# A change to a kernel

A Trainium2 kernel in raw Bass. Each change is traced through the code before it is run; then its result is given, and at the end why.

## The inputs

From the reference program:

~~~python
D_MODEL = 1024
BATCH = 1
SEQ = 512
DEPTH = 1
DEC_BATCH = 8
DEC_SEQ = 4
PAST_LEN = 256
PAGE_SIZE = 128
PLE_DIM = 256
D_FF = 2816
GLA_HEADS = 4
GLA_DK = 64
GLA_DV = 128
GLA_RANK = 16
GLA_GATE_TEMP = 16.0
GLA_CHUNK = 64
SB_HEADS = 8
SB_DH = 64
SB_QBLOCK = 128
SB_BIAS_INIT = -8.0
EPS = 1e-6
GLA_QK_W = GLA_HEADS * GLA_DK
GLA_V_W = GLA_HEADS * GLA_DV
SB_W = SB_HEADS * SB_DH
MIX_WIDTH = GLA_V_W + SB_W
IN_SIZES = (GLA_QK_W, GLA_QK_W, GLA_V_W, GLA_V_W, GLA_RANK, SB_W, SB_W, SB_W)
IN_WIDTH = 2 * GLA_QK_W + 2 * GLA_V_W + GLA_RANK + 3 * SB_W
kernel_name = 'hymba_gla_stickbreak_macaron_decoder_step'
_drawn_inputs = setup_inputs
def setup_inputs(seed: int = 0) -> dict:
    key = jax.random.key(seed)
    ks = jax.random.split(key, 40)
    n_pages = PAST_LEN // PAGE_SIZE
    used = DEC_BATCH * n_pages
    n_pool = used + used // 4
    def nrm(k, shape, scale=1.0):
        return jax.random.normal(k, shape, jnp.float32) * scale
    def gain(k, n):
        return 1.0 + nrm(k, (DEPTH, n), 0.05)
    page_table = jax.random.permutation(ks[0], n_pool)[:used].reshape(DEC_BATCH, n_pages).astype(jnp.int32)
    return {
        'x_prompt': nrm(ks[1], (BATCH, SEQ, D_MODEL)),
        'x_sample': nrm(ks[2], (DEC_BATCH, DEC_SEQ, D_MODEL)),
        'cache_sb_k': nrm(ks[3], (DEPTH, n_pool, PAGE_SIZE, SB_HEADS, SB_DH)),
        'cache_sb_v': nrm(ks[4], (DEPTH, n_pool, PAGE_SIZE, SB_HEADS, SB_DH)),
        'state_gla': nrm(ks[5], (DEPTH, DEC_BATCH, GLA_HEADS, GLA_DK, GLA_DV)),
        'page_table': page_table,
        'p_prompt': nrm(ks[6], (DEPTH, BATCH, SEQ, PLE_DIM)),
        'p_sample': nrm(ks[7], (DEPTH, DEC_BATCH, DEC_SEQ, PLE_DIM)),
        'f1_pre': gain(ks[8], D_MODEL),
        'f1_in': nrm(ks[9], (DEPTH, D_MODEL, 2 * D_FF), D_MODEL ** -0.5),
        'f1_out': nrm(ks[10], (DEPTH, D_FF, D_MODEL), D_FF ** -0.5),
        'f1_post': gain(ks[11], D_MODEL),
        'mix_pre': gain(ks[12], D_MODEL),
        'w_in': nrm(ks[13], (DEPTH, D_MODEL, IN_WIDTH), D_MODEL ** -0.5),
        'gate_w': nrm(ks[14], (DEPTH, GLA_RANK, GLA_QK_W), GLA_RANK ** -0.5),
        'gate_b': nrm(ks[15], (DEPTH, GLA_QK_W), 0.1),
        'gla_norm': gain(ks[16], GLA_DV),
        'sb_norm': gain(ks[17], SB_DH),
        'sb_bias': SB_BIAS_INIT + nrm(ks[28], (DEPTH, SB_HEADS), 0.1),
        'w_out': nrm(ks[18], (DEPTH, MIX_WIDTH, D_MODEL), MIX_WIDTH ** -0.5),
        'mix_post': gain(ks[19], D_MODEL),
        'f2_pre': gain(ks[20], D_MODEL),
        'f2_in': nrm(ks[21], (DEPTH, D_MODEL, 2 * D_FF), D_MODEL ** -0.5),
        'f2_out': nrm(ks[22], (DEPTH, D_FF, D_MODEL), D_FF ** -0.5),
        'f2_post': gain(ks[23], D_MODEL),
        'ple_pre': gain(ks[24], D_MODEL),
        'ple_w_gate': nrm(ks[25], (DEPTH, D_MODEL, D_MODEL), D_MODEL ** -0.5),
        'ple_w_up': nrm(ks[26], (DEPTH, PLE_DIM, D_MODEL), PLE_DIM ** -0.5),
        'ple_post': gain(ks[27], D_MODEL),
    }
def setup_inputs(seed=0):
    import zlib
    import numpy as np
    out = dict(_drawn_inputs(seed))
    spreads = {}
    factors = {'gla_norm': 3.476,
     'sb_bias': 8.0,
     'f2_pre': 2.957,
     'f2_post': 4.226,
     'ple_pre': 19.1,
     'ple_post': 3.482}
    for name, (base, spread) in spreads.items():
        noise = np.random.default_rng([zlib.crc32(name.encode()), seed]).standard_normal(out[name].shape)
        drawn = base * np.exp(spread * noise) if base else spread * noise
        out[name] = __import__('jax').numpy.asarray(drawn.astype(out[name].dtype))
    for name, factor in factors.items():
        out[name] = (out[name] * factor).astype(out[name].dtype)
    return out
~~~

## The kernel

This version passes the check below. Parts that the changes do not touch are left out, as marked.

~~~python
from contextlib import ExitStack
import concourse.bass as bass
from concourse import mybir
F32 = mybir.dt.float32
F32R = mybir.dt.float32r
I32 = mybir.dt.int32
U32 = mybir.dt.uint32
ALU = mybir.AluOpType
ACT = mybir.ActivationFunctionType
P = 128
D_MODEL = 1024
SEQ = 512
DEC_BATCH = 8
DEC_SEQ = 4
N_SAMPLE = DEC_BATCH * DEC_SEQ
T = SEQ + N_SAMPLE
HALF = T // 2
KD = D_MODEL // P
D_FF = 2816
N_PAGES = 2
PLE_DIM = 256
GLA_HEADS, GLA_DK, GLA_DV, GLA_RANK = 4, 64, 128, 16
SB_HEADS, SB_DH = 8, 64
# ... lines 24 to 28 left out
SLOT = 8 * 256
LEVELS = 7
CH = 128
N_CH = SEQ // CH
# ... lines 33 to 35 left out
GQ, GK, GG, SQ, SK, SV, GV = 0, 2, 4, 8, 12, 16, 20
# ... lines 37 to 49 left out
    pairs = (end - first) // 2
# ... lines 51 to 60 left out
    at, w, t = {}, 0, 0
# ... lines 62 to 70 left out
        at[name] = (w, t)
# ... lines 72 to 74 left out
def flat(ap):
    return ap.rearrange("p a t -> p (a t)")
def build(nc, a, o):
    at = plan()
# ... lines 79 to 88 left out
    with ctx:
# ... lines 90 to 93 left out
        PS = ctx.enter_context(nc.psum_tensor("PS", [P, 8, 512], F32))
        x = sb("x", [P, KD, 2, HALF])
        y = sb("y", [P, KD, 2, HALF])
        raw = sb("raw", [P, 2, SLOT])
        with nc.sbuf_tensor("w_hi", [P, 2, SLOT], F32R) as w_hi, nc.sbuf_tensor("w_lo", [P, 2, SLOT], F32R) as w_lo:
            pass
        hold_w = sb("hold_w", [P, 2, 2, SLOT])
# ... lines 101 to 104 left out
        neg_diag = sb("neg_diag", [P, P])
# ... lines 106 to 111 left out
        bias = sb("bias", [P, SB_HEADS])
# ... lines 113 to 116 left out
        rstd = sb("rstd", [P, 2, 2, HALF])
        work = sb("work", [P, 2, T])
        glr = sb("glr", [GLA_RANK, 2, HALF])
        with nc.sbuf_tensor("p_hi", [P, 2, T], F32R) as p_hi, nc.sbuf_tensor("p_lo", [P, 2, T], F32R) as p_lo:
            pass
        extra = sb("extra", [P, 3 * 1280])
        with nc.sbuf_tensor("a_hi", [P, KD, T], F32R) as a_hi, nc.sbuf_tensor("a_lo", [P, KD, T], F32R) as a_lo:
            pass
        with ExitStack() as s:
            k_nat = sb("k_nat", [P, N_CH, 512], F32, s)
            v_nat = sb("v_nat", [P, N_CH, 512], F32, s)
# ... lines 128 to 133 left out
        with nc.sbuf_tensor("h_hi", [P, G_MAX, T], F32R) as h_hi, nc.sbuf_tensor("h_lo", [P, G_MAX, T], F32R) as h_lo:
            pass
        with nc.sbuf_tensor("proj", [P, 24, 2, HALF], F32) as proj:
            pass
        with nc.sbuf_tensor("p_raw", [P, 2, T], F32) as p_raw, nc.sbuf_tensor("e", [P, KD, 2, HALF], F32) as e:
            pass
        hold_h = sb("hold_h", [P, 2 * G_MAX * T])
        def scratch(owner, at_, shape):
            n = 1
            for s_ in shape[1:]:
                n *= s_
            v = owner[0:shape[0], at_:at_ + n]
            if len(shape) == 3:
                return v.rearrange("p (a b) -> p a b", a=shape[1])
            if len(shape) == 4:
                return v.rearrange("p (a b c) -> p a b c", a=shape[1], b=shape[2])
            return v
        work_flat = work[:].rearrange("p a t -> p (a t)")
        gs = scratch(work_flat, 0, [P, 2, HALF])
# ... lines 153 to 169 stand in the diff
        z_new = scratch(sq_flat, 768, [N_SAMPLE, 256])
        z_past = scratch(dead, 3840, [P, 512])
        s_past = scratch(extra_flat, 0, [P, 512])
        s_new = scratch(extra_flat, 512, [N_SAMPLE, 256])
        w_past = scratch(y_flat, 0, [P, 512])
        w_new = scratch(y_flat, 512, [N_SAMPLE, 256])
        att = [scratch(spare[0], 1024 * p, [P, 8, P]) for p in range(2)]
        state = [state_0[:], scratch(spare[1], 0, [P, N_CH, P])]
        state_new = [scratch(dead, 1024 * p, [P, DEC_BATCH, P]) for p in range(2)]
        state_old = scratch(dead, 2048, [P, DEC_BATCH, P])
# ... lines 180 to 194 left out
        names = """vec_in x_in0 x_in1 x_in2 x_in3 x_in4 x_in5 x_in6 x_in7 first_hi first_lo table_in page_in0 page_in1 page_in2 page_in3 vpage_in0 vpage_in1 vpage_in2 vpage_in3 vpage_in4 vpage_in5 vpage_in6 vpage_in7 vpage_in8 vpage_in9 vpage_in10 vpage_in11 vpage_in12 vpage_in13 vpage_in14 vpage_in15
            state_in p_in raw_in0 raw_in1 out_done ident_made ones_made masks_made pool_step
            split_hi split_lo psum_full psum_free0 psum_free1 vec_ready bias_ready
            a_hi_ready a_lo_ready sq_ready sq_used sum_ready rstd_ready log_ready
            upd_ready x_ready g_ready silu_ready h_raw h_hi_ready h_lo_ready
            p_hi_ready p_lo_ready glr_ready
            z_full z_out z_masked abs_ready e_ready soft_log sp_ready c_full d_ready w_ready o_full o_out
            setup_new zs_full zs_out n_out
            la_full la_sum la_abs la_log la_soft_ready cum_ready
# ... lines 204 to 210 stand in the diff
        page_in = [sig[f"page_in{n}"] for n in range(4)]
        vpage_in = [sig[f"vpage_in{n}"] for n in range(16)]
        W0 = {n: v[0] for n, v in at.items()}
        T0 = {n: v[1] for n, v in at.items()}
# ... lines 215 to 217 left out
        def banks(quad, first, n):
            return PS[:, 4 * quad + first:4 * quad + first + n, 0:HALF]
        def full(eng, t, quad_free=None):
            eng.wait_ge(sig["psum_full"], t + 1)
        def ticket(st, name):
            base = T0[name]
            if name in ("f1_up0", "f2_up0", "in", "gate") and st.c >= 1:
                base += 1
# ... lines 226 to 231 stand in the diff
        def _(sp):
            def load(w, slot, parts, wait=True):
                if wait:
                    sp.wait_ge(sig["split_lo"], w - 1)
                for dst, src in parts:
                    sp.dma_start(dst, src).then_inc(raw_in[slot], 16)
            def up(name, g0):
                def parts(st, slot):
                    src = a[f"{name}_in"][bass.ds(g0 + st.n, 1)].rearrange("a p n -> p (a n)")
                    return [(raw[:, slot, c * 1024:(c + 1) * 1024], src[:, c * 1024:(c + 1) * 1024]) for c in range(2)]
                return parts
            def down(name, g0, g):
                def parts(st, slot):
                    src = a[f"{name}_out"][bass.ds(st.n, 1)].rearrange("a p n -> p (a n)")
# ... lines 246 to 248 left out
            def packed(src, at_):
                def parts(st, slot):
                    v_ = src[bass.ds(at_(st), 1)].rearrange("a p n -> p (a n)")
                    return [(raw[:, slot, c * 1024:(c + 1) * 1024], v_[:, c * 1024:(c + 1) * 1024]) for c in range(2)]
                return parts
            def stage(name, n, parts, first=0):
                w0 = W0[name]
                steps(sp, first, n, lambda st: load(w0 + st.n, st.parity(w0), parts(st, st.parity(w0))))
            def pages():
                sp.wait_ge(sig["table_in"], 16)
                page_no = [sp.value_load(table[0:1, j:j + 1], min_val=0, max_val=a["cache_sb_k"].shape[0] - 1)
                           for j in range(DEC_BATCH * N_PAGES)]
                def page(dst, cache, j, landed):
                    sp.dma_start(dst, cache[bass.ds(page_no[j], 1)].rearrange("a s n -> s (a n)")).then_inc(landed, 16)
# ... lines 263 to 276 stand in the diff
                sp.dma_start(x_flat[:, k * T:(k + 1) * T], a["x"][:, k, :]).then_inc(sig[f"x_in{k}"], 16)
            first = up("f1", 0)
            load(1, 1, first(Step(1), 1), wait=False)
            stage("f1_up0", GROUPS[0], first, first=2)
            for name in ("f1", "f2"):
# ... lines 282 to 286 left out
                if name == "f1":
                    for s_, (col, _t) in enumerate(W_IN_STEPS):
                        w = W0["in"] + s_
                        load(w, w % 2, packed(a["w_in"], lambda st: s_)(None, w % 2))
                    w = W0["in"] + 12
                    load(w, w % 2, [(raw[:, w % 2, c * 64:(c + 1) * 64], a["w_glr"][:, c * 64:(c + 1) * 64]) for c in range(2)])
                    out_parts = packed(a["w_out"], lambda st: st.n)
                    for n in range(2):
                        w = W0["out"] + n
                        load(w, w % 2, out_parts(Step(n), w % 2))
                    pages()
                    stage("out", 4, out_parts, first=2)
            w = W0["embed"]
            load(w, w % 2, [(raw[:, w % 2, k * D_MODEL:(k + 1) * D_MODEL], a["ple_w_up"][:, k, :]) for k in range(2)])
            stage("gate", 4, packed(a["ple_w_gate"], lambda st: st.n))
            for k in range(KD):
                sp.wait_ge(sig["x_ready"], 8 * 3 + k + 1)
                sp.dma_start(o[0][:, k, :], x[:, k].rearrange("p a t -> p (a t)")).then_inc(sig["out_done"], 16)
            sp.wait_ge(sig["out_done"], 16 * KD)
            sp.wait_ge(sig["k_stored"], 16)
            sp.wait_ge(sig["v_stored"], 16)
            sp.wait_ge(sig["nat_stored"], 16)
            sp.wait_ge(sig["state_stored"], 16 * 2)
            sp.wait_ge(sig["new_stored"], 16 * 2)
        @block.tensor
        def _(pe):
# ... lines 313 to 317 left out
            def weights(w):
                pe.wait_ge(sig["split_lo"], w + 1)
            def dense(quad, slot, tiles, n_k, rhs, ready=None, stride=None, width=P):
                stride = stride or tiles * width
                for k in range(n_k):
                    if ready:
                        ready(k)
                    for c in range(tiles):
                        cols = slice(k * stride + c * width, k * stride + (c + 1) * width)
                        for n, (wt, act) in enumerate(((w_hi, rhs[0]), (w_hi, rhs[1]), (w_lo, rhs[0]))):
                            for half in range(2):
                                last = mm(PS[0:width, 4 * quad + 2 * c + half, 0:HALF], wt[:, slot, cols],
# ... lines 330 to 332 left out
            def sum_norm(j):
# ... lines 334 to 336 left out
                for half in range(2):
                    last = mm(PS[:, 4 * (t % 2) + half, 0:HALF], ones[:], sum_sq[:, half * HALF:(half + 1) * HALF],
# ... lines 339 to 363 left out
            def embed(s_):
# ... lines 365 to 368 left out
                for k in range(2):
                    for c in range(2):
                        for n, (wt, act) in enumerate(((w_hi, p_hi), (w_hi, p_lo), (w_lo, p_hi))):
                            for half in range(2):
                                col = k * D_MODEL + (2 * s_ + c) * P
                                last = mm(PS[:, 4 * (t % 2) + 2 * c + half, 0:HALF], wt[:, slot, col:col + P],
# ... lines 375 to 392 left out
            dense(quad, st.parity(W0["in"]), 1, KD, A, width=GLA_RANK).then_inc(sig["psum_full"], 1)
            for n, tile in enumerate((SV, GV)):
                t = T0["natural"] + n
                open_t(t)
                for c in range(N_CH):
                    for f in range(4):
                        last = nc.tensor.transpose(PS[:, 4 * (t % 2) + c, f * P:(f + 1) * P],
                                                   flat(proj[:, tile + f])[:, c * P:(c + 1) * P], ident[:])
                last.then_inc(sig["psum_full"], 1)
            t = T0["natural"] + 2
            open_t(t)
            for n, tile in enumerate((SV, GV)):
                for f in range(4):
                    last = nc.tensor.transpose(PS[0:N_SAMPLE, 4 * (t % 2) + n, f * P:(f + 1) * P],
                                               flat(proj[:, tile + f])[:, SEQ:T], ident[:])
# ... lines 408 to 433 stand in the diff
                s_ = sb_s[h % 2]
                pe.wait_ge(sig["sp_ready"], h + 1)
                pe.wait_ge(sig["d_ready"], h)
                mm(PS[:, 4, :], tri[:], s_[:, 0:512], start=True, stop=True)
                mm(PS[:, 5, 0:384], tri[:], s_[:, 512:896], start=True, stop=False)
                mm(PS[:, 5, 0:384], ones[:], s_[:, 128:512], start=False, stop=False)
                mm(PS[:, 5, 128:384], ones[:], s_[:, 896:1152], start=False, stop=False)
                mm(PS[:, 5, 256:384], ones[:], s_[:, 1152:1280], start=False, stop=True)
                mm(PS[:, 6, 0:384], tri[:], s_[:, 896:1280], start=True, stop=False)
# ... lines 443 to 475 stand in the diff
                          q_block[:, p].rearrange("p b n -> p (b n)"), start=True, stop=True)
            last.then_inc(sig["zs_full"], 1)
            def gate_logits(p):
                for half in range(2):
                    last = mm(PS[:, 6 + half, 0:HALF], gate_w[:, p * P:(p + 1) * P], glr[:, half], start=True, stop=True)
                last.then_inc(sig["la_full"], 1)
            pe.wait_ge(sig["d_ready"], SB_HEADS)
            pe.wait_ge(sig["zs_out"], 2)
            gate_logits(0)
            pe.wait_ge(sig["sp_ready"], SB_HEADS + 2)
            new = slice(0, N_SAMPLE)
            mm(PS[:, 0, :], tri[:], s_past, start=True, stop=False)
            mm(PS[:, 0, 0:256], ones[:], s_past[:, 256:512], start=False, stop=False)
            mm(PS[:, 0, 0:256], ones[new, :], s_new, start=False, stop=False)
            mm(PS[:, 0, 256:512], ones[new, :], s_new, start=False, stop=True)
            mm(PS[new, 1, 0:256], tri[new, new], s_new, start=True, stop=True).then_inc(sig["c_full"], 1)
# ... lines 492 to 498 stand in the diff
            for j in range(n_pages):
                b, pg = j // N_PAGES, j % N_PAGES
                pe.wait_ge(vpage_in[j], 16)
                for p in range(4):
                    col = p * 64 + b * 8
                    last = mm(PS[:, 2 + p, b * 8:b * 8 + 8], v_page[j][:, p * P:(p + 1) * P],
                              w_past[:, pg * 256 + col:pg * 256 + col + 8], start=False, stop=(j == n_pages - 1))
                last.then_inc(sig["n_out"], 1)
            def keys_turned(p):
# ... lines 508 to 512 left out
                nc.tensor.transpose(PS[0:N_SAMPLE, 7, 0:P], kl[:, SEQ:T], ident[:]).then_inc(sig["klt_full"], 1)
            def level(g):
# ... lines 515 to 522 left out
                if li == 0:
                    q_, k_ = flat(proj[:, GQ + p]), flat(proj[:, GK + p])
# ... lines 525 to 533 left out
                    last = mm(new_[1], k_[rows_[1], SEQ:T], q_[rows_[1], SEQ:T], start=True, stop=True)
                else:
                    m = number(p, li)
                    q_, k_ = q_lev[m % 2], k_lev[m % 2]
                    pe.wait_ge(sig["lev_q"], m)
                    pe.wait_ge(sig["lev_k"], m)
                    for c in range(N_CH):
                        tok, col = slice(c * P, (c + 1) * P), (c % 2) * 256
                        last = mm(PS[:, b0 + c // 2, col:col + 256].rearrange("p (h t) -> p h t", h=2), k_[:, tok],
                                  q_[:, :, tok], start=True, stop=True)
                    if li <= 2:
                        last = mm(PS[0:N_SAMPLE, 4, 0:2 * N_SAMPLE].rearrange("p (h t) -> p h t", h=2), k_[:, SEQ:T],
                                  q_[:, :, SEQ:T], start=True, stop=True)
                last.then_inc(sig["lev_full"], 1)
            def chunk_states(p):
# ... lines 549 to 551 left out
                for hh in range(2):
                    h = 2 * p + hh
                    for c in range(N_CH):
                        last = mm(PS[64 * hh:64 * hh + 64, 5, c * P:(c + 1) * P],
# ... lines 556 to 558 left out
            def sample_states(p, part):
# ... lines 560 to 564 left out
                for n in range(4):
                    last = mm(PS[:, 6 + n // 2, (n % 2) * 256:(n % 2) * 256 + 256], kl_batch[:, 4 * part + n, :],
                              new_nat[:, 2, p * 256:(p + 1) * 256], start=True, stop=True)
                last.then_inc(sig["sn_full"], 1)
            def sample_outs(p):
# ... lines 570 to 576 left out
                for hh in range(2):
                    h = 2 * p + hh
                    last = mm(out[:, :, hh, :], new_nat[:, 2, h * P:(h + 1) * P],
# ... lines 580 to 633 left out
        def _(act):
            fn = nc.scalar.activation
            def split(st, name, t):
                nxt, w0 = Step(st.c + 1, st.i), W0[name]
                slot, width = nxt.parity(w0), widths[w0 + st.c + 1]
                act.wait_ge(raw_in[slot], 32 * (nxt.half(w0) + 1))
                if t is not None:
                    act.wait_ge(sig["psum_full"], t)
                fn(w_hi[:, slot, 0:width], raw[:, slot, 0:width], ACT.Copy).then_inc(sig["split_hi"], 1)
# ... lines 643 to 711 left out
            for c in range(2):
                act.dma_start(raw[:, 0, c * 1024:(c + 1) * 1024], a["f1_in"][0][:, c * 1024:(c + 1) * 1024]).then_inc(
                    raw_in[0], 16)
            act.dma_start(bias[:], a["bias"]).then_inc(sig["vec_in"], 16)
            act.dma_start(gate_w[:], a["gate_w"][0]).then_inc(sig["vec_in"], 16)
            act.wait_ge(sig["vec_in"], 16 * 3)
            for k in range(KD):
                act.wait_ge(sig[f"x_in{k}"], 16)
                input_tile(k, "f1_pre", 0)
                if k == 0:
                    act.wait_ge(raw_in[0], 32)
                    fn(w_hi[:, 0, 0:1024], raw[:, 0, 0:1024], ACT.Copy).then_inc(sig["first_hi"], 1)
                elif k == 1:
                    fn(w_hi[:, 0, 1024:2048], raw[:, 0, 1024:2048], ACT.Copy).then_inc(sig["split_hi"], 1)
# ... lines 726 to 728 left out
            def in_body(st, t, quad, use):
                if st.c == 12:
                    act.wait_ge(psum_free[1 - quad], (t + 1) // 2)
                    fn(proj[:, GG:GG + 4], proj[:, GG:GG + 4], ACT.Silu).then_inc(sig["gg_ready"], 1)
                    nc.scalar.preload_act_table_set("natural_log_exp_and_others")
            stage("in", 13, in_body, after_first=2, table=ACT.Silu)
            for n, dst in ((1, gv_nat),):
                t = T0["natural"] + n
# ... lines 737 to 755 stand in the diff
                act.wait_ge(sig["e_ready"], n + 1)
                fn(s_, s_, ACT.Ln, bias=1.0).then_inc(sig["soft_log"], 1)
# ... lines 758 to 776 stand in the diff
            weight(SB_HEADS + 1, w_new)
            for p in range(2):
                act.wait_ge(sig["la_abs"], p + 1)
                fn(la_soft, la_soft, ACT.Exp, scale=-1.0).then_inc(sig["la_log"], 1)
                act.wait_ge(sig["la_log"], 2 * p + 1)
                fn(la_soft, la_soft, ACT.Ln, bias=1.0).then_inc(sig["la_log"], 1)
            def pair_decays(p):
                act.wait_ge(sig["cum_ready"], 2)
                fn(q_dec[p], cum[:, p, :], ACT.Exp, scale=1.0 / 16).then_inc(sig["eb_ready"], 1)
                fn(decay_last[:, p, 0:N_CH], cum[:, p, CH - 1:SEQ:CH], ACT.Exp, scale=1.0 / 16)
                fn(decay_last[:, p, N_CH:], cum[:, p, SEQ + DEC_SEQ - 1:T:DEC_SEQ], ACT.Exp,
                   scale=1.0 / 16).then_inc(sig["last_ready"], 1)
                act.wait_ge(sig["kl_diff"], p + 1)
                fn(kl, kl, ACT.Exp, scale=1.0 / 16).then_inc(sig["kl_exp"], 1)
            def outputs(p):
                for hh in range(2):
                    h = 2 * p + hh
                    act.wait_ge(sig["og_full"], h + 1)
                    fn(flat(y[:, h])[:, 0:SEQ], PS[:, 5 + hh, :], ACT.Copy).then_inc(sig["og_out"], 1)
            pair_decays(0)
            for p, li in GLA_LEVELS:
                if li:
# ... lines 799 to 801 left out
                    fn(d_, d_, ACT.Exp, scale=1.0 / 16).then_inc(sig["lev_exp"], 1)
# ... lines 803 to 826 left out
            for i in range(KD):
# ... lines 828 to 833 left out
                fn(r, banks(t % 2, 0, 2), ACT.Ln, bias=eps[:],
                   scale=1.0 / (GLA_DV if i < 4 else SB_DH)).then_inc(psum_free[t % 2], 1)
# ... lines 836 to 881 left out
        def _(dve):
            v = nc.vector
            def split(st, name):
                nxt, w0 = Step(st.c + 1, st.i), W0[name]
                slot, width = nxt.parity(w0), widths[w0 + st.c + 1]
                dve.wait_ge(sig["split_hi"], w0 + nxt.n + 1)
                v.tensor_tensor(w_lo[:, slot, 0:width], raw[:, slot, 0:width],
                                w_hi[:, slot, 0:width].bitcast(F32), ALU.subtract).then_inc(sig["split_lo"], 1)
# ... lines 890 to 955 left out
            for k in range(KD):
                input_tile(k, "f1_pre", 0)
                if k == 0:
                    dve.wait_ge(sig["first_hi"], 1)
                    v.tensor_tensor(w_lo[:, 0, 0:1024], raw[:, 0, 0:1024], w_hi[:, 0, 0:1024].bitcast(F32),
                                    ALU.subtract).then_inc(sig["first_lo"], 1)
                elif k == 1:
                    dve.wait_ge(sig["split_hi"], 1)
                    v.tensor_tensor(w_lo[:, 0, 1024:2048], raw[:, 0, 1024:2048], w_hi[:, 0, 1024:2048].bitcast(F32),
                                    ALU.subtract).then_inc(sig["split_lo"], 1)
# ... lines 966 to 969 left out
            def project(st, t, quad, use):
# ... lines 971 to 974 left out
                elif st.c == 0:
                    for c in range(2):
                        ins = v.scalar_tensor_tensor(proj[:, GQ + c], banks(quad, 2 * c, 2), GLA_DK ** -0.5,
                                                     rstd[:, 0], ALU.mult, ALU.mult)
                    ins.then_inc(psum_free[quad], 1)
                else:
                    v.tensor_tensor(proj[:, bass.ds(2 * st.n, 2)],
                                    banks(quad, 0, 4).rearrange("p (c a) t -> p c a t", c=2),
                                    rstd[:, 0:1].broadcast_to([P, 2, 2, HALF]), ALU.mult).then_inc(psum_free[quad], 1)
            stage("in", 13, project, after_first=2)
            for n, dst, src in ((0, v_nat[:], lambda q: PS[:, 4 * q:4 * q + 4, :]),
                                (2, new_nat[:, 1:3], lambda q: PS[0:N_SAMPLE, 4 * q:4 * q + 2, :])):
# ... lines 987 to 998 stand in the diff
                v.scalar_tensor_tensor(sb_s[h % 2], z_, -1.0, z_, ALU.mult, ALU.max).then_inc(sig["abs_ready"], 1)
            def softplus(n, z_, s_):
# ... lines 1001 to 1034 stand in the diff
            v.scalar_tensor_tensor(z_new, PS[new, 7, 0:256], SB_DH ** -0.5, cols[new, :], ALU.mult,
                                   ALU.add).then_inc(sig["zs_out"], 1)
            dve.wait_ge(sig["zs_out"], 2)
            v.tensor_tensor(z_new, z_new, neg_cols.rearrange("p a b c -> p (a b c)"), ALU.add).then_inc(sig["z_masked"], 1)
            v.scalar_tensor_tensor(s_past, z_past, -1.0, z_past, ALU.mult, ALU.max).then_inc(sig["abs_ready"], 1)
            dve.wait_ge(sig["z_masked"], SB_HEADS + 1)
            v.scalar_tensor_tensor(s_new, z_new, -1.0, z_new, ALU.mult, ALU.max).then_inc(sig["abs_ready"], 1)
            softplus(SB_HEADS, z_past, s_past)
            softplus(SB_HEADS + 1, z_new, s_new)
            dve.wait_ge(sig["c_full"], SB_HEADS + 1)
            v.tensor_tensor(w_past, z_past, PS[:, 0, :], ALU.subtract).then_inc(sig["d_ready"], 1)
            v.tensor_tensor(w_new, z_new, PS[new, 1, 0:256], ALU.subtract).then_inc(sig["d_ready"], 1)
            for p in range(2):
                dve.wait_ge(sig["la_full"], p + 1)
                dve.wait_ge(sig["cum_ready"], p)
                v.tensor_scalar(rstd[:, 0], PS[:, 6:8, 0:HALF], vec[:, 64 + p:65 + p], None,
                                ALU.add).then_inc(sig["la_sum"], 1)
# ... lines 1052 to 1054 left out
                v.scalar_tensor_tensor(la_raw, la_raw, 0.0, la_soft, ALU.min, ALU.subtract).then_inc(sig["la_soft_ready"], 1)
# ... lines 1056 to 1062 left out
            for hh in range(2):
                r = slice(64 * hh, 64 * hh + 64)
                dst = y[r, 4:8].rearrange("p k a t -> p k (a t)")[:, :, SEQ:T].rearrange("p k (b t) -> p k b t", t=DEC_SEQ)
                src = PS[r, 2:6, 0:64].rearrange("p k (b h t) -> p k h b t", h=2, t=DEC_SEQ)[:, :, hh]
                ins = v.tensor_copy(dst, src)
# ... lines 1068 to 1081 left out
            def pair_products(p):
# ... lines 1083 to 1089 left out
                for hh in range(2):
                    r = slice(64 * hh, 64 * hh + 64)
                    ins = v.tensor_copy(q_new[p][r, :, hh, :], q_dec[p][r, SEQ:T].rearrange("p (b t) -> p b t", t=DEC_SEQ))
# ... lines 1093 to 1220 left out
            for n in range(4):
# ... lines 1222 to 1228 left out
                for c in range(2):
                    ins = v.tensor_tensor(work[:, c, :].rearrange("p (a t) -> p a t", a=2), banks(quad, 2 * c, 2),
# ... lines 1231 to 1234 left out
                    v.tensor_tensor(flat(y[:, k]), work[:, c, :], flat(e[:, k]), ALU.mult).then_inc(sig["pg_out"], 1)
            boundary(3, 7, "ple_post")
        @block.gpsimd
        def _(pool):
            g = nc.gpsimd
            made = [0]
            def then(ins):
                ins.then_inc(sig["pool_step"], 1)
                made[0] += 1
                pool.wait_ge(sig["pool_step"], made[0])
# ... lines 1245 to 1297 left out
            pool.dma_start(o[2], proj[:, SK:SK + 4].rearrange("p k a t -> p k (a t)")).then_inc(sig["k_stored"], 16)
            t = T0["natural"]
            pool.wait_ge(psum_free[t % 2], t // 2 + 1)
            pool.dma_start(o[3][0, 0].rearrange("(c p) h d -> p c (h d)", p=P), v_nat[:]).then_inc(sig["v_stored"], 16)
# ... lines 1302 to 1316 stand in the diff
                q_ = proj[r, SQ:SQ + 4].rearrange("p k a t -> p k (a t)")[:, :, SEQ:T].rearrange(
                    "p k (b t) -> p k b t", t=DEC_SEQ)
                then(g.tensor_copy(q_block[r].rearrange("p k b (h t) -> p k b h t", h=2)[:, :, :, hh], q_))
                then(g.tensor_copy(neg_cols.rearrange("p k b (h t) -> p k b h t", h=2)[:, :, :, hh],
                                   neg_new[:].unsqueeze(1).broadcast_to([N_SAMPLE, 4, DEC_BATCH, DEC_SEQ])))
            for p in range(4):
                then(g.tensor_copy(bias_cols[:, p].rearrange("p b (h t) -> p b h t", h=2),
# ... lines 1324 to 1336 stand in the diff
                g.memset(q_lev[m % 2], 0.0).then_inc(sig["q_zero"], 1)
            for p, li in GLA_LEVELS:
                if li:
                    m, n_tok = number(p, li), T if li <= 2 else SEQ
# ... lines 1341 to 1344 left out
                    g.tensor_tensor(k_lev[m % 2][:, 0:n_tok], flat(proj[:, GK + p])[:, 0:n_tok],
# ... lines 1346 to 1352 left out
                if li == 6:
                    pool.wait_ge(sig["state_ready"], N_CH * (p + 1))
                    pool.dma_start(state_out[p], state[p][:, N_CH - 1, :]).then_inc(sig["state_stored"], 16)
# ... lines 1356 to 1371 left out
def kernel(**inputs):
# ... lines 1373 to 1381 left out
    def blocks(w, n):
# ... lines 1383 to 1403 left out
    arrays, ins = {}, {}
    for name, v in data.items():
        v = np.ascontiguousarray(v)
        arrays[f"in_{name}"] = v
        ins[name] = nc.dram_tensor(f"in_{name}", v.shape, mybir.dt.from_np(v.dtype), kind="ExternalInput").ap()
# ... lines 1409 to 1417 left out
~~~

## The check

Each version is built for the chip and then run in the instruction-level simulator with its race detector on. The run must end, and the outputs must be finite and agree with the reference within bounds. A version can fail by a data race, a semaphore race, a deadlock, NaN or inf, wrong values, a read of memory that it has not written, or a refusal by the build. The simulator fills memory that was never written with NaN and refuses most reads of bytes that still belong to an earlier tile.

## Change 1, to the kernel above

~~~diff
--- before.py
+++ after.py
@@ -153,17 +153,18 @@
         us = scratch(work_flat, T, [P, 2, HALF])
         dead = proj[:, SV:SV + 8].rearrange("p k a t -> p (k a t)")
         extra_flat = extra[:]
-        sb_z = [scratch(dead, 1280 * n, [P, 1280]) for n in range(2)]
-        sb_s = [scratch(dead, 2560, [P, 1280]), scratch(extra_flat, 0, [P, 1280])]
-        sb_w = [scratch(extra_flat, 1280 * n, [P, 1280]) for n in (1, 2)]
+        spare = [hold_w[:, n, (at["out"][0] + 1) % 2, :] for n in range(2)]
+        sb_z = [scratch(dead, 1280 * n, [P, 1280]) for n in range(3)] + [scratch(spare[0], 0, [P, 1280])] + [
+            scratch(extra_flat, 1280 * n, [P, 1280]) for n in (1, 2)]
+        sb_s = [scratch(spare[1], 0, [P, 1280]), scratch(extra_flat, 0, [P, 1280])]
         x_flat = x[:].rearrange("p k a t -> p (k a t)")
         y_flat = y[:].rearrange("p k a t -> p (k a t)")
         sq_flat = sq[:].rearrange("p a t -> p (a t)")
         k_page = scratch(y_flat, 0, [P, 4, 512])
-        spare = [hold_w[:, n, (at["out"][0] + 1) % 2, :] for n in range(2)]
-        v_page = [k_nat[:, c] for c in range(N_CH)] + [
-            w_[:, c * 512:(c + 1) * 512] for w_ in spare for c in range(4)] + [v_nat[:, c] for c in range(N_CH)]
-        q_pad = [rstd[:, n].rearrange("p a t -> p (a t)") for n in range(2)]
+        PAGE_UNIT = [(1, 1), (1, 2), (2, 1), (2, 2), (3, 1), (3, 1), (3, 2), (3, 2)]
+        raw_free = raw[:, at["out"][0] % 2, :]
+        v_page = [k_nat[:, c] for c in range(N_CH)] + [raw_free[:, c * 512:(c + 1) * 512] for c in range(4)] + [
+            spare[1][:, c * 512:(c + 1) * 512] for c in range(4)] + [v_nat[:, c] for c in range(N_CH)]
         q_block = scratch(sq_flat, 0, [P, 4, DEC_BATCH, 8])
         bias_cols = scratch(sq_flat, 256, [P, 4, DEC_BATCH, 8])
         neg_cols = scratch(sq_flat, 512, [N_SAMPLE, 4, DEC_BATCH, 8])
@@ -204,7 +205,7 @@
             eb_ready qe_ready kl_diff kl_exp kl_ready klt_full klt_out klb_ready last_ready
             lev_diff lev_exp lev_q lev_k lev_full att_out u_full state_ready
             og_full og_out on_full on_out sn_full sn_decayed sn_out
-            q_zero diag_half qz_ready q_pad_ready k_stored v_stored nat_stored state_stored new_stored m_mid pg_ready pg_sig pg_out gg_ready m_sq m_norm m_ready rows_out""".split()
+            q_zero diag_half qz_ready k_stored v_stored nat_stored state_stored new_stored m_mid pg_ready pg_sig pg_out gg_ready m_sq m_norm m_ready rows_out""".split()
         sig = {n: sem(n) for n in names}
         raw_in = [sig["raw_in0"], sig["raw_in1"]]
         psum_free = [sig["psum_free0"], sig["psum_free1"]]
@@ -226,6 +227,8 @@
             return base + st.n, st.parity(base), st.half(base)
         def embed_ticket(s_):
             return T0["embed"] + s_ - 1 if s_ else T0["embed_first"]
+        def unit_pages(p, u):
+            return list(enumerate(b for b in range(DEC_BATCH) if PAGE_UNIT[b] == (p, u)))
         SPLIT_EARLY = ("f1_up0", "in", "f2_up0")
         block = ctx.enter_context(nc.Block())
         @block.sync
@@ -263,14 +266,18 @@
                 sp.wait_ge(sig["upd_ready"], KD)
                 for j in range(DEC_BATCH * N_PAGES):
                     if j >= 4:
-                        sp.wait_ge(sig["z_full"], (j - 4) // N_PAGES + 3)
+                        p_, u_ = PAGE_UNIT[(j - 4) // N_PAGES]
+                        sp.wait_ge(sig["z_full"], 3 * p_ + u_ + 1)
                     page(k_page[:, j % 4, :], a["cache_sb_k"], j, page_in[j % 4])
                 for j in range(DEC_BATCH * N_PAGES):
                     if j == 0:
                         full(sp, T0["natural"] - 1)
+                        sp.wait_ge(sig["split_lo"], W0["out"] + 1)
+                    elif j == 8:
+                        sp.wait_ge(sig["c_full"], SB_HEADS - 1)
                     elif j == 12:
                         sp.wait_ge(sig["v_stored"], 16)
-                        sp.wait_ge(sig["o_full"], SB_HEADS)
+                        sp.wait_ge(sig["o_full"], SB_HEADS // 2)
                     page(v_page[j], a["cache_sb_v"], j, vpage_in[j])
             sp.dma_start(table[:], a["page_table"].rearrange("b n -> (b n)").unsqueeze(0)).then_inc(sig["table_in"], 16)
             for k in range(KD):
@@ -408,26 +415,33 @@
             last.then_inc(sig["psum_full"], 1)
             for quad in range(2):
                 pe.wait_ge(psum_free[quad], (T0["merge"] + 1 - quad) // 2)
-            def prompt_z(h):
-                p = h // 2
-                k_, q_ = flat(proj[:, SK + p]), q_pad[h % 2]
-                pe.wait_ge(sig["z_out"], h)
-                pe.wait_ge(sig["q_pad_ready"], h + 1)
-                for j in range(4):
-                    mm(PS[:, 0, j * P:(j + 1) * P], k_[:, j * P:(j + 1) * P], q_[:, j * P:(j + 1) * P],
-                       start=True, stop=True)
-                mm(PS[:, 1, 0:384], k_[:, 0:P], q_[:, P:SEQ], start=True, stop=True)
-                mm(PS[:, 2, 0:256], k_[:, P:2 * P], q_[:, 2 * P:SEQ], start=True, stop=True)
-                mm(PS[:, 2, 256:384], k_[:, 2 * P:3 * P], q_[:, 3 * P:SEQ], start=True,
-                   stop=True).then_inc(sig["z_full"], 1)
-            def page_z(b):
-                pe.wait_ge(sig["z_out"], b + 2)
+            def prompt_z(p, u):
+                n = 3 * p + u
+                banks_ = ((0, 1), (2, 7))[n % 2]
+                k_, q_ = flat(proj[:, SK + p]), flat(proj[:, SQ + p])
+                if n >= 2:
+                    pe.wait_ge(sig["z_out"], n - 1)
+                if u == 0:
+                    blocks = [(j * P, j, j * P, (j + 1) * P) for j in range(4)]
+                elif u == 1:
+                    blocks = [(0, 0, P, SEQ)]
+                else:
+                    blocks = [(0, 1, 2 * P, SEQ), (256, 2, 3 * P, SEQ)]
+                for col, j, q0, q1 in blocks:
+                    for hh in range(2):
+                        r = slice(64 * hh, 64 * hh + 64)
+                        last = mm(PS[:, banks_[hh], col:col + q1 - q0], k_[r, j * P:(j + 1) * P], q_[r, q0:q1],
+                                  start=True, stop=True)
+                for at_, b in unit_pages(p, u):
+                    last = page_z(b, PS[:, banks_[at_], 384:448])
+                last.then_inc(sig["z_full"], 1)
+            def page_z(b, out):
                 for pg in range(N_PAGES):
                     j = N_PAGES * b + pg
                     pe.wait_ge(page_in[j % 4], 16 * (j // 4 + 1))
                     for p in range(4):
-                        col = 384 + pg * 32 + p * 8
-                        last = mm(PS[:, 2, col:col + 8], k_page[:, j % 4, p * P:(p + 1) * P], q_block[:, p, b, :],
+                        col = pg * 32 + p * 8
+                        last = mm(out[:, col:col + 8], k_page[:, j % 4, p * P:(p + 1) * P], q_block[:, p, b, :],
                                   start=True, stop=True)
                 return last
             def prompt_sums(h):
@@ -443,33 +457,39 @@
                 mm(PS[:, 6, 0:256], ones[:], s_[:, 256:512], start=False, stop=False)
                 mm(PS[:, 6, 128:256], ones[:], s_[:, 1152:1280], start=False, stop=False)
                 mm(PS[:, 6, 256:384], ones[:], s_[:, 384:512], start=False, stop=True).then_inc(sig["c_full"], 1)
-            def prompt_out(h):
-                r, bank, w_ = slice(64 * (h % 2), 64 * (h % 2) + 64), 3, sb_w[h % 2]
-                pe.wait_ge(sig["w_ready"], h + 1)
-                pe.wait_ge(sig["o_out"], h)
-                out, off = PS[r, bank], [512, 896, 1152]
+            def prompt_out(p):
+                pe.wait_ge(sig["w_ready"], 2 * p + 2)
+                pe.wait_ge(sig["o_out"], p)
+                off = [512, 896, 1152]
                 for j in range(4):
-                    v_ = v_nat[:, j, h * SB_DH:(h + 1) * SB_DH]
-                    last = mm(out[:, j * P:(j + 1) * P], v_, w_[:, j * P:(j + 1) * P], start=(j == 0), stop=(j in (0, 3)))
-                    if j < 3:
-                        n = (3 - j) * P
-                        mm(out[:, (j + 1) * P:SEQ], v_, w_[:, off[j]:off[j] + n], start=(j == 0), stop=False)
+                    for wide in range(2 if j < 3 else 1):
+                        for hh in range(2):
+                            h = 2 * p + hh
+                            out, w_ = PS[64 * hh:64 * hh + 64, 3], sb_z[h % 6]
+                            v_ = v_nat[:, j, h * SB_DH:(h + 1) * SB_DH]
+                            if wide:
+                                n = (3 - j) * P
+                                last = mm(out[:, (j + 1) * P:SEQ], v_, w_[:, off[j]:off[j] + n], start=(j == 0), stop=False)
+                            else:
+                                last = mm(out[:, j * P:(j + 1) * P], v_, w_[:, j * P:(j + 1) * P], start=(j == 0),
+                                          stop=(j in (0, 3)))
                 last.then_inc(sig["o_full"], 1)
-            prompt_z(0)
-            for h in range(SB_HEADS):
-                if h == 0:
-                    prompt_z(1)
-                    pe.wait_ge(sig["setup_new"], 1)
-                elif h + 1 < SB_HEADS:
-                    page_z(h - 1)
-                    prompt_z(h + 1)
-                else:
-                    page_z(h - 1).then_inc(sig["z_full"], 1)
-                prompt_sums(h)
-                if h >= 1:
-                    prompt_out(h - 1)
-            page_z(SB_HEADS - 1).then_inc(sig["z_full"], 1)
-            prompt_out(SB_HEADS - 1)
+            pairs = SB_HEADS // 2
+            for p, u in ((0, 0), (0, 1), (0, 2), (1, 0)):
+                prompt_z(p, u)
+            pe.wait_ge(sig["setup_new"], 1)
+            prompt_z(1, 1)
+            for p in range(pairs):
+                prompt_sums(2 * p)
+                if p + 1 < pairs:
+                    prompt_z(p + 1, 2)
+                if p:
+                    prompt_out(p - 1)
+                prompt_sums(2 * p + 1)
+                if p + 2 < pairs:
+                    prompt_z(p + 2, 0)
+                    prompt_z(p + 2, 1)
+            prompt_out(pairs - 1)
             n_pages = DEC_BATCH * N_PAGES
             for p in range(4):
                 last = mm(PS[0:N_SAMPLE, 7, p * 64:(p + 1) * 64], flat(proj[:, SK + p])[:, SEQ:T],
@@ -492,7 +512,7 @@
             pe.wait_ge(sig["la_sum"], 1)
             gate_logits(1)
             pe.wait_ge(sig["w_ready"], SB_HEADS + 2)
-            pe.wait_ge(sig["o_out"], SB_HEADS)
+            pe.wait_ge(sig["o_out"], SB_HEADS // 2)
             for p in range(4):
                 mm(PS[:, 2 + p, 0:64], new_nat[:, 1, p * P:(p + 1) * P], w_new[:, p * 64:(p + 1) * 64],
                    start=True, stop=False)
@@ -737,19 +757,23 @@
                 full(act, t)
                 fn(dst[:], PS[:, 4 * (t % 2):4 * (t % 2) + 4, :], ACT.Copy).then_inc(psum_free[t % 2], 1)
             act.wait_ge(sig["psum_full"], T0["merge"])
-            def page_logits(b):
+            def page_logits(b, src):
                 return fn(z_past.rearrange("p (q b n) -> p q b n", q=8, b=DEC_BATCH)[:, :, b, :],
-                          PS[:, 2, 384:448].rearrange("p (q n) -> p q n", q=8), ACT.Copy)
-            def logits(h):
-                z_ = sb_z[h % 2]
-                act.wait_ge(sig["z_full"], h + 1)
-                if h >= 2:
-                    page_logits(h - 2)
-                if h >= 2:
-                    act.wait_ge(sig["d_ready"], h - 1)
-                fn(z_[:, 0:512], PS[:, 0, :], ACT.Identity, bias=bias[:, h:h + 1], scale=SB_DH ** -0.5)
-                fn(z_[:, 512:1280].rearrange("p (a n) -> p a n", a=2), PS[:, 1:3, 0:384], ACT.Identity,
-                   bias=bias[:, h:h + 1], scale=SB_DH ** -0.5).then_inc(sig["z_out"], 1)
+                          src.rearrange("p (q n) -> p q n", q=8), ACT.Copy)
+            def logits(p, u):
+                n = 3 * p + u
+                banks_ = ((0, 1), (2, 7))[n % 2]
+                act.wait_ge(sig["z_full"], n + 1)
+                if u == 0 and p >= 3:
+                    act.wait_ge(sig["o_full"], p - 2)
+                first, width = ((0, 512), (512, 384), (896, 384))[u]
+                for hh in range(2):
+                    h = 2 * p + hh
+                    ins = fn(sb_z[h % 6][:, first:first + width], PS[:, banks_[hh], 0:width], ACT.Identity,
+                             bias=bias[:, h:h + 1], scale=SB_DH ** -0.5)
+                for at_, b in unit_pages(p, u):
+                    ins = page_logits(b, PS[:, banks_[at_], 384:448])
+                ins.then_inc(sig["z_out"], 1)
             def log_part(n, s_):
                 act.wait_ge(sig["abs_ready"], n + 1)
                 fn(s_, s_, ACT.Exp, scale=-1.0).then_inc(sig["e_ready"], 1)
@@ -758,19 +782,26 @@
             def weight(n, w_):
                 act.wait_ge(sig["d_ready"], n + 1)
                 fn(w_, w_, ACT.Exp).then_inc(sig["w_ready"], 1)
-            logits(0)
+            pairs = SB_HEADS // 2
+            for u in range(3):
+                logits(0, u)
             log_part(0, sb_s[0])
-            for h in range(SB_HEADS):
-                if h + 1 < SB_HEADS:
-                    logits(h + 1)
-                else:
-                    act.wait_ge(sig["z_full"], h + 2)
-                    page_logits(h - 1).then_inc(sig["z_out"], 1)
-                if h + 1 < SB_HEADS:
-                    log_part(h + 1, sb_s[(h + 1) % 2])
-                weight(h, sb_w[h % 2])
-            act.wait_ge(sig["z_full"], SB_HEADS + 2)
-            page_logits(SB_HEADS - 1).then_inc(sig["z_out"], 1)
+            log_part(1, sb_s[1])
+            logits(1, 0)
+            logits(1, 1)
+            for p in range(pairs):
+                if p + 1 < pairs:
+                    logits(p + 1, 2)
+                weight(2 * p, sb_z[2 * p % 6])
+                if p + 1 < pairs:
+                    log_part(2 * p + 2, sb_s[0])
+                weight(2 * p + 1, sb_z[(2 * p + 1) % 6])
+                if p + 2 < pairs:
+                    logits(p + 2, 0)
+                if p + 1 < pairs:
+                    log_part(2 * p + 3, sb_s[1])
+                if p + 2 < pairs:
+                    logits(p + 2, 1)
             log_part(SB_HEADS, s_past)
             log_part(SB_HEADS + 1, s_new)
             weight(SB_HEADS, w_past)
@@ -987,12 +1018,15 @@
                 t = T0["natural"] + n
                 full(dve, t)
                 v.tensor_copy(dst, src(t % 2)).then_inc(psum_free[t % 2], 1)
+            def masked(p):
+                dve.wait_ge(sig["z_out"], 3 * p + 1)
+                for hh in range(2):
+                    diag = sb_z[(2 * p + hh) % 6][:, 0:512].rearrange("p (j q) -> p j q", j=4)
+                    v.tensor_tensor(diag, diag, neg_diag[:].unsqueeze(1).broadcast_to([P, 4, P]),
+                                    ALU.add).then_inc(sig["z_masked"], 1)
             def magnitudes(h):
-                z_ = sb_z[h % 2]
-                dve.wait_ge(sig["z_out"], h + 1)
-                diag = z_[:, 0:512].rearrange("p (j q) -> p j q", j=4)
-                v.tensor_tensor(diag, diag, neg_diag[:].unsqueeze(1).broadcast_to([P, 4, P]),
-                                ALU.add).then_inc(sig["z_masked"], 1)
+                z_ = sb_z[h % 6]
+                dve.wait_ge(sig["z_out"], 3 * (h // 2) + 3)
                 dve.wait_ge(sig["z_masked"], h + 1)
                 if h >= 2:
                     dve.wait_ge(sig["c_full"], h - 1)
@@ -1001,34 +1035,43 @@
                 dve.wait_ge(sig["soft_log"], n + 1)
                 v.scalar_tensor_tensor(s_, z_, 0.0, s_, ALU.max, ALU.add).then_inc(sig["sp_ready"], 1)
             def exponents(h):
-                z_, w_ = sb_z[h % 2], sb_w[h % 2]
+                z_ = sb_z[h % 6]
                 dve.wait_ge(sig["c_full"], h + 1)
-                if h >= 2:
-                    dve.wait_ge(sig["o_full"], h - 1)
-                v.tensor_tensor(w_[:, 0:512], z_[:, 0:512], PS[:, 4, :], ALU.subtract)
-                v.tensor_tensor(w_[:, 512:1280].rearrange("p (a n) -> p a n", a=2),
+                v.tensor_tensor(z_[:, 0:512], z_[:, 0:512], PS[:, 4, :], ALU.subtract)
+                v.tensor_tensor(z_[:, 512:1280].rearrange("p (a n) -> p a n", a=2),
                                 z_[:, 512:1280].rearrange("p (a n) -> p a n", a=2), PS[:, 5:7, 0:384],
                                 ALU.subtract).then_inc(sig["d_ready"], 1)
-            def head_out(h):
-                r = slice(64 * (h % 2), 64 * (h % 2) + 64)
-                dve.wait_ge(sig["o_full"], h + 1)
-                v.tensor_copy(flat(y[:, 4 + h // 2])[r, 0:SEQ], PS[r, 3, :]).then_inc(sig["o_out"], 1)
+            def pair_out(p):
+                dve.wait_ge(sig["o_full"], p + 1)
+                v.tensor_copy(flat(y[:, 4 + p])[:, 0:SEQ], PS[:, 3, :]).then_inc(sig["o_out"], 1)
+            pairs = SB_HEADS // 2
+            masked(0)
             magnitudes(0)
+            magnitudes(1)
             softplus(0, sb_z[0], sb_s[0])
-            for h in range(SB_HEADS):
-                if h + 1 < SB_HEADS:
-                    magnitudes(h + 1)
-                exponents(h)
-                if h + 1 < SB_HEADS:
-                    softplus(h + 1, sb_z[(h + 1) % 2], sb_s[(h + 1) % 2])
-                if h >= 1:
-                    head_out(h - 1)
-            head_out(SB_HEADS - 1)
+            softplus(1, sb_z[1], sb_s[1])
+            masked(1)
+            for p in range(pairs):
+                exponents(2 * p)
+                if p + 1 < pairs:
+                    magnitudes(2 * p + 2)
+                if p >= 1:
+                    pair_out(p - 1)
+                if p + 1 < pairs:
+                    softplus(2 * p + 2, sb_z[(2 * p + 2) % 6], sb_s[0])
+                exponents(2 * p + 1)
+                if p + 1 < pairs:
+                    magnitudes(2 * p + 3)
+                if p + 2 < pairs:
+                    masked(p + 2)
+                if p + 1 < pairs:
+                    softplus(2 * p + 3, sb_z[(2 * p + 3) % 6], sb_s[1])
+            pair_out(pairs - 1)
             new = slice(0, N_SAMPLE)
             cols = bias_cols.rearrange("p a b c -> p (a b c)")
             dve.wait_ge(sig["setup_new"], 1)
             dve.wait_ge(sig["zs_full"], 1)
-            dve.wait_ge(sig["z_out"], SB_HEADS + 2)
+            dve.wait_ge(sig["z_out"], 3 * SB_HEADS // 2)
             v.scalar_tensor_tensor(z_past.rearrange("p (a n) -> p a n", a=2),
                                    z_past.rearrange("p (a n) -> p a n", a=2), SB_DH ** -0.5,
                                    cols.unsqueeze(1).broadcast_to([P, 2, 256]), ALU.mult, ALU.add).then_inc(sig["zs_out"], 1)
@@ -1302,15 +1345,6 @@
             t = T0["natural"] + 2
             pool.wait_ge(psum_free[t % 2], t // 2 + 1)
             pool.dma_start(o[5][0].rearrange("b t h d -> (b t) (h d)"), new_nat[:, 1, :]).then_inc(sig["nat_stored"], 16)
-            def query(h):
-                r = slice(64 * (h % 2), 64 * (h % 2) + 64)
-                if h >= 2:
-                    pool.wait_ge(sig["z_full"], h - 1)
-                g.tensor_copy(q_pad[h % 2][r, 0:SEQ], flat(proj[:, SQ + h // 2])[r, 0:SEQ]).then_inc(sig["q_pad_ready"], 1)
-                pool.wait_ge(sig["q_pad_ready"], h + 1)
-            for h in range(2):
-                then(g.memset(q_pad[h], 0.0))
-                query(h)
             then(g.memset(q_block, 0.0))
             for hh in range(2):
                 r = slice(64 * hh, 64 * hh + 64)
@@ -1324,13 +1358,11 @@
                                    bias[:, 2 * p:2 * p + 2].unsqueeze(1).unsqueeze(3).broadcast_to(
                                        [P, DEC_BATCH, 2, DEC_SEQ])))
             pool.sem_inc(sig["setup_new"], 1)
-            for h in range(2, SB_HEADS):
-                query(h)
             old = a["state_gla"][0].rearrange("b (p h) d v -> p (h d) b v", p=2)
             new_out = o[6][0].rearrange("b (p h) d v -> p (h d) b v", p=2)
             state_out = o[4][0, 0].rearrange("(p h) d v -> p (h d) v", p=2)
             pool.wait_ge(sig["c_full"], SB_HEADS)
-            pool.wait_ge(sig["d_ready"], SB_HEADS)
+            pool.wait_ge(sig["o_full"], SB_HEADS // 2)
             pool.dma_start(state_old, old[0]).then_inc(sig["state_in"], 16)
             for m, used in ((1, 4), (2, DEC_BATCH * N_PAGES)):
                 pool.wait_ge(sig["n_out"], used)
~~~

### Trace

1. Hunks in order.
- Buffers: `sb_z` grows to six (three in `dead`, `spare[0]`, two in `extra`); `sb_s[0]` moves to `spare[1]`; `sb_w`, `q_pad` go; `v_page[4..7]` move to `raw_free`; `PAGE_UNIT` added.
- `q_pad_ready` removed; `unit_pages` added.
- Sync: new `z_full`, `split_lo`, `c_full`, `o_full` waits.
- PE: `prompt_z(p, u)` on banks (0,1)/(2,7) with 64-row operands; `prompt_out(p)` on bank 3; new loop; `o_out` wait 4.
- ACT: `logits(p, u)`, new order.
- DVE: `masked`, in-place `exponents`, `pair_out`, `z_out` wait 12.
- Pool: `query` removed; `state_old` waits `o_full` 4.

2. Counts. With n = 3p+u, PE issues n = 0..4, then p=0: 5, 6, 7; p=1: 8, 9, 10; p=2: 11. ACT `logits` runs the same order. `z_full` and `z_out` end at 12, matching `3 * SB_HEADS // 2`. `o_full`, `o_out` end at 4. `z_masked`: 4 × 2 = 8, so the later wait of 9 still means `z_new`. Each of these has one incrementing engine.

3. Bank reuse in `prompt_z`. Unit n shares banks with n−2; `z_out >= n - 1` means logits 0..n−2 are done. Bank 7 is written again by the sample logits after `prompt_out(3)`. Its last reader is `logits(3,2)` (n=11, banks 2, 7). `prompt_out(3)` waits `w_ready >= 8`, incremented by ACT after that read; the Trainium skill (PSUM — Partial Sum Buffer) gives ScalarE a strict FIFO queue. Ordered.

4. Row tiles. hh=0 uses rows 0–63, hh=1 rows 64–127. The same skill page forbids two row tiles writing one bank at once. Within a unit hh=0 writes `banks_[0]`, hh=1 `banks_[1]`: separate. Does `page_z` break this? It is a full 128-row matmul into `banks_[at_]` columns 384:448, directly after the hh=1 tile. The measured collision is for different row tiles of one tiling mode; the page matmul occupies all rows, overlapping both tiles, and matmuls start and complete in program order. How the detector treats a 64-row write followed by a 128-row write to one bank is not settled by printed lines; this stays as a residual risk. Page units have u = 1, 2 with width 384, so columns are disjoint, and every matmul is start+stop.

5. Key pages. Batches map to n = 4, 5, 7, 8, 10, 10, 11, 11. j=4,5 wait `z_full >= 5` (batch 0 read at n=4); j=8 waits 8 (batch 2, n=7); j=12 waits 11 (batch 4); j=14 waits 11 (batch 5). Deadlock at n=10? It needs batches 4, 5 = j 8..11, which wait for 8 and 9: earlier units. n=11 needs j 12..15, waiting 11: after n=10. No cycle. `page_in[s]` semaphores: the next DMA on a slot issues only after PE consumed the previous one, so 16-steps are unambiguous. `k_page` is `y_flat` 0:2048; `pair_out` writes from 4 × 544 = 2176. Disjoint. `q_block` is first read at n=4, after the `setup_new` wait.

6. `sb_z` reuse. Heads 6, 7 reuse `sb_z[0]`, `sb_z[1]`; `logits(3,0)` waits `o_full >= 1`, the end of `prompt_out(0)`, the last reader. Cycle? `logits(3,0)` sits in ACT trip p=1 after `weight(3)`; `prompt_out(0)` in PE trip 1 needs `w_ready >= 2` and precedes `prompt_z(3,0)`. Clear.

7. First writes to `spare`. Is slot `(W0["out"]+1)%2` idle? It aliases `w_hi`/`w_lo` of the glr step (W0["in"]+12 = W0["out"]−1, same parity). That slot already held `v_page`, gated at `full(T0["natural"] - 1)`. Now `logits(1,0)` and `magnitudes(0)` write it after `z_full`, which PE raises after those matmuls. The next split, `W0["out"]+1`, lies in left-out lines. `dead` 2560:3840 as `sb_z[2]` was `sb_s[0]` before; PE waits both `psum_free` counts before any `prompt_z`, so the SV/GV transposes are finished.

8. `raw_free`. Slot `W0["out"]%2`; `split_lo >= W0["out"]+1` means split W0["out"] read it (DVE waited `split_hi`). The early split is made in stage "in" (`nxt = st.c + 1`); its issue lines are left out. The next writer is the load of out step 2, waiting `split_lo >= W0["out"]+1` only, which is already met! It is issued right after `pages()` on sync. Does anything hold it until PE read `v_page[4..7]`?

9. Following it. `load(w0+2)`: `sp.wait_ge(split_lo, w - 1)` = W0["out"]+1, the same value waited at j=0. The printed `pages()` ends with `page(v_page[15], ...)`; no `n_out` wait appears; line 263–276 in the diff show the loop followed directly by the `table` DMA. So sync passes j=12's waits (`v_stored`, `o_full >= 4`), issues j=12..15, then `dma_start(raw[:, slot, c*1024:...], w_out step 2)` with slot = `(w0+2)%2` = `W0["out"]%2`, covering columns 0:2048, all of `v_page[4..7]`.
In the old code the same wait was safe: slot held only out step 0, released by that very count. Now the slot holds value pages. PE reads them in the `n_pages` loop after `w_ready >= 10`, well after `o_full` reaches 4, with only `vpage_in[j]` waits. Sync never waits on `vpage_in[4..7]` or `n_out`. The skill (DMA: Bandwidth & Descriptors) states DMAs on one queue are not ordered without a completion wait. Hence the weight load is unordered against both the page DMA writes and the PE reads, and in time lands before those reads. `steps` is left out; `load` itself carries the only printed wait.

10. Index check on step 9. Does count W0+1 mean split W0 done? `weights(w)` waits `split_lo >= w + 1`; `load(w)` waits `w - 1`, i.e. split w−2 done. Confirmed: load W0+2 needs only split W0.

11. Remaining places. `v_page[8..11]` in `spare[1]` overlap `sb_s[0]` (heads 0,2,4,6); `c_full >= 7` follows `prompt_sums(6)`, which follows `softplus(6)`. Fine. `v_page[12..15]` wait `o_full >= 4`. `state_old` (`dead` 2048:3072) overlaps `sb_z[1]`, `sb_z[2]`; `o_full >= 4` covers head 7. `prompt_out`: j=0 issues start=True twice per half bank on disjoint columns; j=1's narrow matmul lands in 128:256, set by the wide write, and accumulates; the halves are different quadrants. `magnitudes(h)` waits `c_full >= h-1` before reusing `sb_s`. In-place `exponents` follows `softplus` through `c_full`. DVE order `exponents(0)`, `magnitudes(2)` needs `z_out >= 6`, from `logits(1,2)`, needing `prompt_z(1,2)` after `prompt_sums(0)`: reachable.

12. Weighing. Counts close and no cycle was found. The unordered load of out step 2 into `raw_free` against the page DMAs and PE reads of `v_page[4..7]` is present on every schedule; it would also corrupt sample values, but the race detector should report it at the access. The row-tile question of step 4 is only possible and falls in the same class. A data race is forecast.

Verdict before the run: it fails with a data race (chance of passing: 6 in 100).

### Result

The version failed with a data race.

~~~text
RaceCondition: Single-core race (core 0)
WRITE(raw) without proper synchronization with prior op WRITE(raw) that updates vpage_in4 to 16, but this WRITE only waited on vpage_in4 >= 0. Both are SDMA packets (numbered per (queue, engine) ring, over the whole run, in the order their producers registered them): prior is packets on HWDGE queue of SP (qSPDynamicHW) engines 0,1,2,3,4,5,6,7,8,9,10,11,12,13,14,15 (#133 on engine 0); current is packets on HWDGE queue of SP (qSPDynamicHW) engines 0,1,2,3,4,5,6,7,8,9,10,11,12,13,14,15 (#145 on engine 0): same ring (engine 0), but no packet from #133 up to (not including) #145 carries DMB or WB,  [cut]
Prior Instruction I-506 :  SP DMACopy out=[dt.float32@raw_set+2048:[[4096, 128], [1, 512]], R64[SP_bcreg0_lo:SP_bcreg0_hi]] in=[dt.float32@in_cache_sb_v_set:R[SP_tmp_431][[512, 128], [1, 512]], R64[SP_bcreg0_lo:SP_bcreg0_hi]] queue=qSPDynamicHW mode=Copy oob_is_err=True cce_op=AluOpType.bypass single_packet=False ant_dge_precooked=True  update:S[vpage_in4]+=16
Current Instruction I-522 :  SP DMACopy wait:S[split_lo]>=52 out=[dt.float32@raw_set+2048:[[4096, 128], [1, 1024]]] in=[dt.float32@in_w_out_set+524288:[[2048, 128], [1, 1024]]] queue=qSPDynamicHW mode=Copy oob_is_err=True cce_op=AluOpType.bypass single_packet=False ant_dge_precooked=True  update:S[raw_in1]+=16
~~~

## Trying a fix

Step 9 found it. I-506 is the page DMA into v_page[4], updating vpage_in4; I-522 is out step 2's load, waiting only split_lo>=52 and updating raw_in1. The packet text is cut. The load needs n_out >= 8, raised once PE has read pages 0 to 7.

~~~diff
--- before.py
+++ after.py
@@ -303,4 +303,5 @@
                         load(w, w % 2, out_parts(Step(n), w % 2))
                     pages()
+                    sp.wait_ge(sig["n_out"], 8)
                     stage("out", 4, out_parts, first=2)
             w = W0["embed"]
~~~

PE raises n_out once per page, after waiting vpage_in[j], so a count of 8 orders the load behind both the page writes and the reads of v_page[4..7]. Every page DMA is issued before the new wait, and no printed step up to that count needs out step 2, so no cycle appears. A hidden second fault is the main risk: the row tiles of step 4, or a left-out line that used the old buffers. Chance of passing: 80 in 100.

The patched version passed the check.

The run confirms that ordering the out step 2 load behind `n_out >= 8` clears the reported race and that no second fault hid behind it in the check; the patched version was not run on a chip. It cures the fault. Count 8 is the smallest that covers pages 4 to 7. It gives up the overlap of that load with the work before page 7 is read. The printed code shows no other place to mend.

## Why change 1 failed

The rule comes from the Trainium skill (DMA: Bandwidth & Descriptors): only a completion wait orders a DMA that reads or writes bytes behind an earlier DMA's write of them, and sharing a queue is no substitute. In the patched version PE makes that wait, on `vpage_in[j]`, and passes the order on through `n_out`.

In the original kernel `split_lo >= w - 1` sufficed: the slot held only out step 0, and no page lay in `raw`.

A chip could be harmed too: nothing holds the weight load behind PE's reads of those pages, so `w_out` data can be read as values (not run).

The trace in hindsight. Steps 8 to 10 decided it, and they hold: the message confirms the slot, the wait and the DMA-against-DMA pair.

Step 9 also named PE's reads as a second unordered pair; the `n_out` wait closes it in the patched version. Its claim of no further sync wait could not be settled from the printed code, since `steps` is left out; the message shows only the `split_lo` wait on the load. Steps 7 and 8 rested on left-out split lines, as they said.

The patched version keeps the 64-row writes followed by 128-row `page_z` writes from step 4, so the detector accepts them; on a chip that is not run.

To carry over. When a change lends a slot of a rotating DMA staging buffer to new data, find the next load into that slot and check that its wait covers both the landing of the new DMAs and their last reader, since the old release count covers only the old contents.
